# A change to a kernel

A Trainium2 kernel in Tile. Each change is traced through the code before it is run; then its result is given, and at the end why.

## The reference

~~~python
import jax, jax.numpy as jnp
from jax import lax
import numpy as np
D_MODEL = 1024
BATCH = 1
SEQ = 2048
DEPTH = 1
GRID_W = 64
N_HEADS = 8
N_KV_HEADS = 2
HEAD_DIM = 64
GQA_GROUP = N_HEADS // N_KV_HEADS
ATTN_WIDTH = N_HEADS * HEAD_DIM
KV_WIDTH = N_KV_HEADS * HEAD_DIM
LRU_WIDTH = D_MODEL - ATTN_WIDTH
LRU_BLOCKS = 8
LRU_BLOCK = LRU_WIDTH // LRU_BLOCKS
LRU_C = 8.0
LRU_CONV_W = 4
D_FF = 3 * D_MODEL
FFN_CONV_W = 3
Q_BLOCK = 128
ROPE_THETA = 10000.0
EPS = 1e-6
IN_WIDTH = ATTN_WIDTH + 2 * KV_WIDTH + 2 * LRU_WIDTH
kernel_name = "hymba_attn_rglru_convffn_encoder"
def rms_norm(x, g):
    xf = x.astype(jnp.float32)
    y = xf * lax.rsqrt(jnp.mean(xf * xf, axis=-1, keepdims=True) + EPS)
    return (y * g.astype(jnp.float32)).astype(x.dtype)
def depthwise_conv(x, w, b, left, right):
    y = lax.conv_general_dilated(
        x, w[:, None, :].astype(x.dtype), window_strides=(1,), padding=[(left, right)],
        dimension_numbers=("NWC", "WIO", "NWC"), feature_group_count=x.shape[-1])
    return y + b.astype(x.dtype)
def rope_1d(x, pos):
    d = x.shape[-1]
    inv_freq = 1.0 / (ROPE_THETA ** (jnp.arange(0, d, 2, dtype=jnp.float32) / d))
    ang = pos.astype(jnp.float32)[:, None] * inv_freq[None, :]
    cos = jnp.cos(ang)[None, :, None, :]
    sin = jnp.sin(ang)[None, :, None, :]
    xf = x.astype(jnp.float32)
    x1, x2 = xf[..., : d // 2], xf[..., d // 2:]
    return jnp.concatenate([x1 * cos - x2 * sin, x2 * cos + x1 * sin], axis=-1).astype(x.dtype)
def axial_rope(x, row, col):
    half = x.shape[-1] // 2
    return jnp.concatenate([rope_1d(x[..., :half], row), rope_1d(x[..., half:], col)], axis=-1)
def block_attention(q, k, v):
    B, S = q.shape[0], q.shape[1]
    nb = S // Q_BLOCK
    qg = q.reshape(B, nb, Q_BLOCK, N_KV_HEADS, GQA_GROUP, HEAD_DIM).transpose(1, 0, 2, 3, 4, 5)
    def one_block(qb):
        s = jnp.einsum("bqkgd,bskd->bkgqs", qb, k).astype(jnp.float32)
        p = jax.nn.softmax(s, axis=-1).astype(v.dtype)
        return jnp.einsum("bkgqs,bskd->bqkgd", p, v)
    o = lax.map(one_block, qg)
    return o.transpose(1, 0, 2, 3, 4, 5).reshape(B, S, ATTN_WIDTH)
def _linear_combine(left, right):
    a1, b1 = left
    a2, b2 = right
    return a1 * a2, a2 * b1 + b2
def rg_lru(xc, wa, ba, wx, bx, lam, reverse):
    B, S, _ = xc.shape
    xf = xc.astype(jnp.float32)
    xb = xf.reshape(B, S, LRU_BLOCKS, LRU_BLOCK)
    r = jax.nn.sigmoid(jnp.einsum("bshi,hij->bshj", xb, wa.astype(jnp.float32)) + ba.astype(jnp.float32))
    i = jax.nn.sigmoid(jnp.einsum("bshi,hij->bshj", xb, wx.astype(jnp.float32)) + bx.astype(jnp.float32))
    r = r.reshape(B, S, LRU_WIDTH)
    i = i.reshape(B, S, LRU_WIDTH)
    log_a = LRU_C * r * jax.nn.log_sigmoid(lam.astype(jnp.float32))
    a = jnp.exp(log_a)
    mult = jnp.sqrt(-jnp.expm1(2.0 * log_a))
    start = S - 1 if reverse else 0
    mult = jnp.where((jnp.arange(S) == start)[None, :, None], 1.0, mult)
    b = mult * i * xf
    _, h = lax.associative_scan(_linear_combine, (a, b), reverse=reverse, axis=1)
    return h
def setup_inputs(seed: int = 0) -> dict:
    key = jax.random.key(seed)
    ks = jax.random.split(key, 32)
    f32 = jnp.float32
    def nrm(k, shape, scale):
        return jax.random.normal(k, shape, f32) * scale
    def gain(k, shape):
        return 1.0 + 0.02 * jax.random.normal(k, shape, f32)
    def lam_init(k):
        u = jax.random.uniform(k, (DEPTH, LRU_WIDTH), f32, 0.9, 0.999)
        a = u ** (1.0 / LRU_C)
        return jnp.log(a) - jnp.log1p(-a)
    L = DEPTH
    return {
        "x": jax.random.normal(ks[0], (BATCH, SEQ, D_MODEL), f32),
        "norm1_g": gain(ks[1], (L, D_MODEL)),
        "w_in": nrm(ks[2], (L, D_MODEL, IN_WIDTH), D_MODEL ** -0.5),
        "q_norm_g": gain(ks[3], (L, HEAD_DIM)),
        "k_norm_g": gain(ks[4], (L, HEAD_DIM)),
        "lru_conv_w": nrm(ks[5], (L, LRU_CONV_W, LRU_WIDTH), LRU_CONV_W ** -0.5),
        "lru_conv_b": nrm(ks[6], (L, LRU_WIDTH), 0.01),
        "wa_f": nrm(ks[7], (L, LRU_BLOCKS, LRU_BLOCK, LRU_BLOCK), LRU_BLOCK ** -0.5),
        "ba_f": nrm(ks[8], (L, LRU_BLOCKS, LRU_BLOCK), 0.01),
        "wx_f": nrm(ks[9], (L, LRU_BLOCKS, LRU_BLOCK, LRU_BLOCK), LRU_BLOCK ** -0.5),
        "bx_f": nrm(ks[10], (L, LRU_BLOCKS, LRU_BLOCK), 0.01),
        "lam_f": lam_init(ks[11]),
        "wa_b": nrm(ks[12], (L, LRU_BLOCKS, LRU_BLOCK, LRU_BLOCK), LRU_BLOCK ** -0.5),
        "ba_b": nrm(ks[13], (L, LRU_BLOCKS, LRU_BLOCK), 0.01),
        "wx_b": nrm(ks[14], (L, LRU_BLOCKS, LRU_BLOCK, LRU_BLOCK), LRU_BLOCK ** -0.5),
        "bx_b": nrm(ks[15], (L, LRU_BLOCKS, LRU_BLOCK), 0.01),
        "lam_b": lam_init(ks[16]),
        "w_out": nrm(ks[17], (L, D_MODEL, D_MODEL), D_MODEL ** -0.5),
        "norm2_g": gain(ks[18], (L, D_MODEL)),
        "w_up": nrm(ks[19], (L, D_MODEL, 2 * D_FF), D_MODEL ** -0.5),
        "up_conv_w": nrm(ks[20], (L, FFN_CONV_W, 2 * D_FF), FFN_CONV_W ** -0.5),
        "up_conv_b": nrm(ks[21], (L, 2 * D_FF), 0.01),
        "w_down": nrm(ks[22], (L, D_FF, D_MODEL), D_FF ** -0.5),
        "final_g": gain(ks[23], (D_MODEL,)),
    }
def reference(x, norm1_g, w_in, q_norm_g, k_norm_g, lru_conv_w, lru_conv_b,
              wa_f, ba_f, wx_f, bx_f, lam_f, wa_b, ba_b, wx_b, bx_b, lam_b,
              w_out, norm2_g, w_up, up_conv_w, up_conv_b, w_down, final_g):
    B, S, _ = x.shape
    rows = S // GRID_W
    row = jnp.repeat(jnp.arange(rows, dtype=jnp.int32), GRID_W)
    col = jnp.tile(jnp.arange(GRID_W, dtype=jnp.int32), rows)
    splits = [ATTN_WIDTH, ATTN_WIDTH + KV_WIDTH, ATTN_WIDTH + 2 * KV_WIDTH,
              ATTN_WIDTH + 2 * KV_WIDTH + LRU_WIDTH]
    for l in range(DEPTH):
        h = rms_norm(x, norm1_g[l])
        z = h @ w_in[l]
        q, k, v, xr, yr = jnp.split(z, splits, axis=-1)
        q = rms_norm(q.reshape(B, S, N_HEADS, HEAD_DIM), q_norm_g[l])
        k = rms_norm(k.reshape(B, S, N_KV_HEADS, HEAD_DIM), k_norm_g[l])
        q = axial_rope(q, row, col) * (HEAD_DIM ** -0.5)
        k = axial_rope(k, row, col)
        v = v.reshape(B, S, N_KV_HEADS, HEAD_DIM)
        attn_out = block_attention(q, k, v)
        xc = depthwise_conv(xr, lru_conv_w[l], lru_conv_b[l], 2, 1)
        h_fwd = rg_lru(xc, wa_f[l], ba_f[l], wx_f[l], bx_f[l], lam_f[l], False)
        h_bwd = rg_lru(xc, wa_b[l], ba_b[l], wx_b[l], bx_b[l], lam_b[l], True)
        lru_out = ((h_fwd + h_bwd) * jax.nn.gelu(yr.astype(jnp.float32))).astype(x.dtype)
        mixed = jnp.concatenate([attn_out, lru_out], axis=-1) @ w_out[l]
        x = x + mixed
        h = rms_norm(x, norm2_g[l])
        u = depthwise_conv(h @ w_up[l], up_conv_w[l], up_conv_b[l], 1, 1)
        gate, val = jnp.split(u, 2, axis=-1)
        x = x + (jax.nn.gelu(gate) * val) @ w_down[l]
    return rms_norm(x, final_g)
_drawn_inputs = setup_inputs
def setup_inputs(seed=0):
    import zlib
    import numpy as np
    out = dict(_drawn_inputs(seed))
    spreads = {}
    factors = {'norm1_g': 4.126,
     'q_norm_g': 8.0,
     'k_norm_g': 8.0,
     'ba_f': 43.027,
     'bx_f': 40.27,
     'ba_b': 47.772,
     'bx_b': 43.629,
     'norm2_g': 11.763,
     'up_conv_b': 22.38,
     'final_g': 8.447}
    for name, (base, spread) in spreads.items():
        noise = np.random.default_rng([zlib.crc32(name.encode()), seed]).standard_normal(out[name].shape)
        drawn = base * np.exp(spread * noise) if base else spread * noise
        out[name] = __import__('jax').numpy.asarray(drawn.astype(out[name].dtype))
    for name, factor in factors.items():
        out[name] = (out[name] * factor).astype(out[name].dtype)
    return out
~~~

## The kernel

This version passes the check below. Parts that the changes do not touch are left out, as marked.

~~~python
import math
from contextlib import ExitStack
import numpy as np
import concourse.bass as bass
import concourse.tile as tile
from concourse import mybir
from concourse._compat import with_exitstack
F32 = mybir.dt.float32
F32R = mybir.dt.float32r
BF16 = mybir.dt.bfloat16
I32 = mybir.dt.int32
AF = mybir.ActivationFunctionType
ALU = mybir.AluOpType
AX = mybir.AxisListType
PSUM = bass.MemoryType.PSUM
DRAM = bass.MemoryType.DRAM
S = 2048
D = 1024
KT = 8
# ... lines 20 to 23 left out
CT = 4
FT = 24
# ... lines 26 to 31 left out
def advance(g, n):
    for _ in range(n):
        next(g, None)
def tail_part(g, n):
    for _ in range(n):
        next(g, None)
        yield
def chain(*gens):
    for g in gens:
        yield from g
def run_all(*streams):
    live = [[g, 0, n] for g, n in streams if g is not None]
    while live:
        live.sort(key=lambda s: (s[1] + 1) / s[2])
        s = live[0]
        try:
            next(s[0])
            s[1] += 1
        except StopIteration:
            live.remove(s)
# ... lines 52 to 59 left out
    for _ in main:
        pass
@with_exitstack
def block_kernel(ctx, tc, x, g1, wqkv, wxy, qkg, rope, cw, cb, wg, bg, lam, w_out, g2,
                 w_up, ucw, ucb, w_down, gf, ident, out):
    nc = tc.nc
    ACT, DVE, POOL, PE, SP = nc.scalar, nc.vector, nc.gpsimd, nc.tensor, nc.sync
    def dma(out, in_, eng=SP):
        eng.dma_start(out=raw_bits(out), in_=raw_bits(in_))
    const = ctx.enter_context(tc.tile_pool(name="const", bufs=1))
    dram = ctx.enter_context(tc.tile_pool(name="dram", bufs=1, space=DRAM))
# ... lines 71 to 81 left out
    g_d = [dram.tile([128, S], F32, name=f"g_d{f}") for f in range(FT)]
# ... lines 83 to 89 left out
        for _ in range(3):
            newton(v, y, t)
        return y
    def inv_sqrt(pool, ss, n, scale, tag):
        v = pool.tile([128, n], F32, tag=f"{tag}v", name=f"{tag}v")
        y = pool.tile([128, n], F32, tag=f"{tag}y", name=f"{tag}y")
        t = pool.tile([128, n], F32, tag=f"{tag}t", name=f"{tag}t")
        ACT.activation(out=y, in_=ss, func=AF.Sqrt, scale=scale, bias=eps_s)
        DVE.tensor_scalar(v, ss, scale, EPS, ALU.mult, ALU.add)
        DVE.reciprocal(out=y, in_=y)
        newton(v, y, t)
        return y
    def newton(v, y, t):
        DVE.tensor_tensor(out=t, in0=y, in1=y, op=ALU.mult)
        DVE.scalar_tensor_tensor(out=t, in0=t, scalar=-0.5, in1=v, op0=ALU.mult, op1=ALU.mult)
        DVE.scalar_tensor_tensor(out=y, in0=t, scalar=1.5, in1=y, op0=ALU.add, op1=ALU.mult)
    def split(hi, lo, src, e_hi, e_lo):
        if e_hi is ACT:
            ACT.activation(out=hi, in_=src, func=AF.Copy)
        elif e_hi is POOL:
            POOL.tensor_scalar(hi, src, 1.0, 1.0, ALU.mult, ALU.mult)
        else:
            DVE.tensor_copy(hi, src)
        e_lo.tensor_tensor(out=lo, in0=src, in1=f32(hi), op=ALU.subtract)
# ... lines 114 to 127 left out
    with tc.manual_schedule():
# ... lines 129 to 133 left out
        def opener(stack, side="left"):
            def pool(name, bufs, **kw):
                return stack.enter_context(tc.tile_pool(name=name, bufs=bufs, side=side, **kw))
            return pool
# ... lines 138 to 140 left out
        xp = pool("xp", 4)
# ... lines 142 to 150 left out
        rawp = pool("b_raw", 2)
        phy = ExitStack()
        wyp = opener(phy, "right")("b_wy", 1)
        xt, hT = {}, {}
# ... lines 155 to 160 left out
        def inv_rms0():
            for r in range(4):
                y = rstd1[:, r:r + 1]
                ss = t2p.tile([128, 2], F32, tag="ss", name="ss")
# ... lines 165 to 169 left out
        def prep(b, first, eng):
            for r0 in (0, 2):
                if first:
                    ss = t2p.tile([128, 2], F32, tag="ss", name="ss")
# ... lines 174 to 186 left out
        def trans(b, after, on_dve=()):
# ... lines 188 to 260 left out
        def lru_conv(s, e, b, ct):
# ... lines 262 to 264 left out
            src = lambda j: xr[b, ct][:, o + j - 2:o + j - 2 + n]
# ... lines 266 to 343 left out
        def lru_of(b):
            todo = [(s, e, {}) for s, e in pieces[b]]
            while todo:
                s, e, xcs = todo.pop(0)
                ahead = None
                if todo:
                    s2, e2, xcs2 = todo[0]
# ... lines 351 to 353 left out
        phx = ExitStack()
# ... lines 355 to 359 left out
        def load_w(ct):
            wp = wxp if ct < CT else wyp
            if ct in (2, 3):
                raw = [gyp.tile([128, 512], F32, tag="gy", name="raw").rearrange("p (a b) -> p a b", b=128)
                       for _ in range(2)]
                for j in range(2):
                    dma(out=raw[j], in_=wxy[ct][:, j * 4:j * 4 + 4, :])
            else:
                t = rawp.tile([128, KT, 128], F32, tag="raw", name="raw")
                dma(out=t, in_=wxy[ct])
                raw = [t[:, 0:4], t[:, 4:8]]
            hi = wp.tile([128, KT, 128], F32R, name=f"wx_hi{ct}")
            lo = wp.tile([128, KT, 128], F32R, name=f"wx_lo{ct}")
            wx[ct] = hi, lo
            return raw
        def split_w(ct, raw, e_hi=POOL, e_lo=POOL):
# ... lines 376 to 440 left out
        raw = [load_w(0)]
        dma(out=idn, in_=ident)
        dma(out=g1_s, in_=g1)
        raw += [load_w(ct) for ct in (1, 2, 3)]
        for t, src in ((cw_s, cw), (cb_s, cb), (lam_s, lam), (bg_s, bg), (g2_s, g2)):
# ... lines 446 to 462 left out
        raws = []
        more = iter([(slice(k, k + 2), slice(0, 512)) for k in range(0, KT, 2)]
                    + [(slice(k, k + 4), slice(512, 768)) for k in range(0, KT, 4)])
        def load_raw():
            cut = next(more, None)
            if cut:
                w = cut[1].stop - cut[1].start
                raws.append(rawp.tile([128, 1024 // w, w], F32, tag="raw", name="raw"))
# ... lines 471 to 492 left out
        with ExitStack() as ph:
            pool = opener(ph)
            wp = pool("a_w", 1)
            s1 = pool("a_s1", 1)
            sp_ = pool("a_s", 2)
# ... lines 498 to 524 left out
            def kv_proj(b, tg=None):
# ... lines 526 to 529 left out
                def mm(r, k):
# ... lines 531 to 533 left out
                    for n, (lh, rh) in enumerate(((hi, wk_hi), (hi, wk_lo), (lo, wk_hi))):
                        PE.matmul(ps[r], lhsT=lh[:, r * 128:(r + 1) * 128], rhs=rh[:, k, :],
                                  start=k == 0 and n == 0, stop=k == KT - 1 and n == 2)
                def done(r):
                    sq = s1.tile([128, 128], F32, tag="sqk", name="sq")
# ... lines 539 to 544 left out
                    DVE.tensor_tensor(out=vhl[:, r, :, 0:64], in0=vps, in1=f32(vhl[:, r, :, 64:128]), op=ALU.subtract)
                    if r == 3:
                        dma(out=v_d[b], in_=vhl)
                        zk_t[b, "y"] = inv_sqrt(sp_, ssk, 8, 1.0 / HD, "r8")
                yield from products(4, mm, done, tg)
            def to_dram(zs, d, pp=None, tp=None, via=False, fp=None):
                if tp is None:
# ... lines 552 to 554 left out
                t = (pp or sp_).tile([128, 2, 512], F32R, tag="plo" if pp else "t", name="t")
                if via:
                    f = fp or sp_.tile([128, 512], F32, tag="sq", name="tf")
                    ACT.activation(out=f, in_=tp, func=AF.Copy)
                    ACT.activation(out=t[:, 0], in_=f, func=AF.Copy)
                    POOL.tensor_tensor(out=t[:, 1], in0=f, in1=f32(t[:, 0]), op=ALU.subtract)
                else:
                    split(t[:, 0], t[:, 1], tp, ACT, DVE)
                dma(out=d.rearrange("e p q -> p e q"), in_=t)
            def k_rope(b, tab):
# ... lines 565 to 567 left out
                t2 = sp_.tile([128, 4, KV, HD], F32, tag="sq", name="t2")
# ... lines 569 to 580 left out
            def q_proj(b, tg=None):
                ssq = sp_.tile([128, 32], F32, tag="ssq", name="ssq")
                zq_t[b] = []
                ps = {}
                def mm(r, k):
# ... lines 586 to 588 left out
                    for n, (lh, rh) in enumerate(((hi, wq_hi), (hi, wq_lo), (lo, wq_hi))):
                        PE.matmul(ps[r], lhsT=lh[:, r * 128:(r + 1) * 128], rhs=rh[:, k, :],
                                  start=k == 0 and n == 0, stop=k == KT - 1 and n == 2)
                def done(r):
                    sq = sp_.tile([128, 512], F32, tag="sq", name="sq")
# ... lines 594 to 598 left out
                    zq_t[b].append(z)
                    if r % 2:
                        zq_t[b, r // 2] = (rsqrt if b == 3 else inv_sqrt)(sp_, ssq[:, r * 8 - 8:r * 8 + 8], 16, 1.0 / HD, "r16")
                yield from products(4, mm, done, tg)
            def q_post(b, tab):
                for r0 in (0, 2):
                    y = zq_t[b, r0 // 2].rearrange("p (r h o) -> p r h o", r=2, o=1)
                    zs = [zq_t[b][r].rearrange("p (h d) -> p h d", d=HD) for r in (r0, r0 + 1)]
                    t2 = [sp_.tile([128, 8, HD], F32, tag="sq", name="t2") for _ in range(2)]
                    e1 = e2 = (POOL, POOL if (b, r0) == (0, 2) else DVE)
                    for i, z in enumerate(zs):
                        e1[i].tensor_tensor(out=z, in0=z, in1=y[:, i].to_broadcast([128, 8, HD]), op=ALU.mult)
                    for i, e in enumerate(e2):
# ... lines 612 to 615 left out
                    for i, z in enumerate(zs):
# ... lines 617 to 626 left out
            def idle(n):
                for _ in range(n):
# ... lines 629 to 637 left out
            ps_k = None
# ... lines 639 to 643 left out
            phr.close()
            rpool = opener(phk, "right")
            kvp = rpool("c_kv", 1)
            kc_ = rpool("c_k", 1)
            qp = rpool("c_q", 3)
            zps.append(opener(phz, "right")("a_z2", 4))
            phq = ExitStack()
            ps_k = opener(phq, "right")("a_pk", 2, space=PSUM)
            hpx.append(opener(phh)("a_hx", 1))
# ... lines 653 to 713 left out
            for b in (2, 1):
                weave(q_proj(b, trans(b, b - 1)), 16,
                      (chain(k_rope(b + 1, tabs[b + 1]), k_out(b + 1), q_post(b + 1, tabs[b + 1])), 4, 0, 16))
# ... lines 717 to 720 left out
            phq.close()
            ps_mx = opener(phk, "right")("c_pmx", 1, space=PSUM)
            ps_k = None
            load_q(0)
            load_q(1)
            weave(kv_proj(0, trans(0, None)), 16,
                  (chain(k_rope(1, tabs[1]), k_out(1), q_post(1, tabs[1])), 4, 0, 12))
# ... lines 728 to 730 left out
            weave(q_proj(0), 16, (k_rope(0, tabs[0]), 1, 0, 1), (chain(k_out(0), load_k(0), q_out(1)), 6, 3, 8),
                  (pre, 4, 2, 6), (pre, 4, 9, 16), (post, 1, 10, 11))
            advance(post, 1)
            max_row(0)
            run_all((pre, 4))
            phh.close()
        phx.close()
        ph1.close()
        phw = ExitStack()
        pool = opener(phw)
# ... lines 741 to 744 left out
        wo_hi = wop.tile([128, KT, D], F32R, name="wo_hi")
        wo_lo = wop.tile([128, KT, D], F32R, name="wo_lo")
        stb = wop.tile([128, CT], F32, name="stb")
        def split_wo():
            for k in range(KT):
                raw = lp.tile([128, D], F32, tag="l", name="raw")
                dma(out=raw, in_=w_out[:, k, :])
                yield
                ACT.activation(out=wo_hi[:, k, :], in_=raw, func=AF.Copy)
                yield
                for j in range(4):
                    cols = slice(j * 256, j * 256 + 256)
                    POOL.tensor_tensor(out=wo_lo[:, k, cols], in0=raw[:, cols], in1=f32(wo_hi[:, k, cols]),
                                       op=ALU.subtract)
# ... lines 759 to 763 left out
        def mix_parts(v):
            cols = slice(v * 256, (v + 1) * 256)
            def load(ct):
                t = lp.tile([128, 4, 256], F32, tag="l", name="l")
                dma(out=t, in_=lru_d[ct][:, :, cols])
                return t
            def parts(pool, src, t):
                m = mix_tile(pool, t)
                hi, lo = m[:, 0:256], m[:, 256:512]
                split(hi, lo, src, ACT, DVE)
                return hi, lo
            ld = [load(0), load(1)]
            c, half = divmod(v, 2)
            early = ops_[-1] is not lp
            if early:
# ... lines 779 to 791 left out
            for ct in (0, 1):
                lru_part(ct)
                ld.append(load(ct + 2))
                yield
            if not early:
# ... lines 797 to 805 left out
            if early:
# ... lines 807 to 810 left out
        with ExitStack() as ph:
            pool = opener(ph)
# ... lines 813 to 817 left out
            ps_ab = pool("c_pab", 1, space=PSUM)
            ps_s = pool("c_ps", 2, space=PSUM)
# ... lines 820 to 831 left out
            def prob(m):
                if m >= 8 * NU:
                    return
                ps = sps.pop(m)
# ... lines 836 to 840 left out
            def prob_lo(m):
                p, p_hi = pfs.pop(m)
                p_lo = plp.tile([128, 2, 512], F32R, tag="plo", name="plo")
                DVE.tensor_tensor(out=p_lo, in0=p, in1=f32(p_hi), op=ALU.subtract)
# ... lines 845 to 853 left out
            def pv_lo(m):
                u, i = divmod(m, 8)
                p_hi, p_lo = probs.pop(m)
# ... lines 857 to 863 left out
            def finish(u):
# ... lines 865 to 870 left out
                else:
                    pool = fp if half else fp2
                    e = pool.tile([128, 512], F32, tag=f"a{half}", name="fa")
                    z = pool.tile([128, 512], F32, tag=f"b{half}", name="fb")
                ACT.activation(out=e, in_=pa.pop(u), func=AF.Copy)
                yield
                ACT.activation(out=z[0:65], in_=pb.pop(u), func=AF.Copy)
# ... lines 878 to 888 left out
                e0, y, z0 = parts.pop((c, p))
# ... lines 890 to 916 left out
            def attention():
# ... lines 918 to 921 left out
                for m in range(8 * NU):
# ... lines 923 to 934 left out
                    for g in ends:
                        next(g, None)
                    if m in LATE:
                        next(late)
                    if m == LATE[-1] + 1:
                        phz.close()
                        fp2 = opener(phk, "right")("c_f2", 2)
# ... lines 942 to 956 left out
                pv_lo(m - 1)
                for g in ends:
                    yield from g
                yield from finish(NU - 1)
            att = attention()
            advance(att, 40)
            run_all((split_wo(), 48), (tail_part(att, 212), 212))
            run_all((att, 10), (mix_parts(2 * NB - 1), 7))
        phk.close()
        phb, pht, phs, phf = ExitStack(), ExitStack(), ExitStack(), ExitStack()
        pool = opener(phb)
        ops_.append(pool("d_o", 1))
        mlps[0] = pool("d_ml0", 1)
# ... lines 970 to 976 stand in the diff
        phx = ExitStack()
        axp = opener(phx, "right")("e_ax", 1)
        rpool = opener(pht, "right")
        xp = rpool("d_x", 5)
        hs = rpool("d_hs", 4)
# ... lines 982 to 988 stand in the diff
                dma(out=xt[n], in_=x[n * 128:(n + 1) * 128, :])
        def emit_out(v):
            ss = sp_.tile([128, 2], F32, tag="ss", name="ss")
            x1t[v] = []
            for r in range(2):
                n0 = 2 * v + 1 - r
                rows = slice((1 - r) * 128, (2 - r) * 128)
                ps = [ps_m.tile([128, 512], F32, tag="po", name="po") for _ in range(2)]
                x1 = xt.pop(n0)
                for i in range(2):
                    n = 0
                    for k in (4, 5, 6, 7, 0, 1, 2, 3):
                        hi, lo = mix[v, k]
                        for lh, rh in ((hi, wo_hi), (hi, wo_lo), (lo, wo_hi)):
                            PE.matmul(ps[i], lhsT=lh[:, rows], rhs=rh[:, k, i * 512:(i + 1) * 512],
                                      start=n == 0, stop=n == 23)
                            n += 1
                        if k % 2:
                            yield
                    cols = slice(i * 512, i * 512 + 512)
                    DVE.tensor_tensor(out=x1[:, cols], in0=ps[i], in1=x1[:, cols], op=ALU.add)
                junk = sp_.tile([128, D], BF16, tag="junk", name="junk")
                ACT.activation(out=junk, in_=x1, func=AF.Square, accum_out=ss[:, r:r + 1])
# ... lines 1012 to 1018 stand in the diff
            w = 3
            a, y, b, rr = (hs.tile([128, 512], F32, tag="st", name="fl") for _ in range(4))
            sc = sp_.tile([128, 8], F32, tag="sc", name="sc")
            dma(out=sc, in_=sig_d[w].rearrange("h (p q) -> (h p) q", q=8))
            for half in range(2):
                rows = slice(half * 64, half * 64 + 64)
                for i, t in enumerate((a, y, b)):
                    dma(out=t[rows], in_=last_d[half, i * 64:i * 64 + 64])
            yield
            DVE.reciprocal(out=sc, in_=sc)
            POOL.tensor_tensor(out=a, in0=a, in1=y, op=ALU.add)
            POOL.tensor_tensor(out=a, in0=a, in1=b, op=ALU.add)
            yield
# ... lines 1032 to 1035 left out
            yield
            POOL.tensor_tensor(out=a, in0=a, in1=rr, op=ALU.mult)
            yield
            dma(out=o_d[0][3], in_=a)
        def emit_h2(v):
            src = x1t.pop(v)
            for k0 in range(0, KT, 2):
                tp = ps_t[-1].tile([128, 2, 256], F32, tag="tp", name="tp")
                for j in range(2):
                    for r in range(2):
                        PE.transpose(tp[:, j, (1 - r) * 128:(2 - r) * 128],
                                     src[r][:, (k0 + j) * 128:(k0 + j + 1) * 128], idn)
                t = hs.tile([128, 2, 256], F32, tag="st", name="st")
                ACT.activation(out=t[:, 0], in_=tp[:, 0], func=AF.Copy, scale=g2_s[:, k0:k0 + 1])
# ... lines 1050 to 1061 stand in the diff
                raw = rawp.tile([128, KT, 128], F32, tag="raw", name="raw")
# ... lines 1063 to 1102 stand in the diff
            yield s2, POOL
            POOL.tensor_tensor(out=a21, in0=a11, in1=a21, op=ALU.subtract)
# ... lines 1105 to 1130 stand in the diff
                next(last, None)
            h2_ = emit_h2(v + 1) if v + 1 < NV else iter(())
            advance(nxt, 1)
            advance(out_, 2)
# ... lines 1135 to 1146 stand in the diff
            else:
                nxt = iter(())
# ... lines 1149 to 1171 stand in the diff
            for n, (lh, rh) in enumerate(((whi, hi), (whi, lo), (wlo, hi))):
                PE.matmul(ps, lhsT=lh, rhs=rh, start=start and n == 0, stop=stop and n == 2, skip_group_check=more)
# ... lines 1174 to 1218 stand in the diff
        def copy(out, ps):
            ACT.activation(out=out, in_=ps, func=AF.Copy)
# ... lines 1221 to 1256 stand in the diff
            load_w(i + 2)
            b = {}
            for slot, j in enumerate((0, 1, 2, 3, 4, 5, 6)):
                own = {4: 0, 5: 3, 6: 2}.get(j, j)
                ps = b[j] = bank(own) if own == j else b[own]
# ... lines 1262 to 1354 stand in the diff
                    t = x1s[c, r] = xp.tile([128, D], F32, tag="x", name="x1_t")
                    dma(out=t, in_=x1_d[c][r])
            def down(n, r):
                c, f = units[n]
                if f == 0:
                    po[r] = [ps_d.tile([128, 512], F32, tag=f"o{r}{j}", name="po") for j in range(2)]
                g, w = gw[n]
                rows = slice(r * 128, (r + 1) * 128)
                for j in range(2):
                    cols = slice(j * 512, (j + 1) * 512)
                    for m, (a, b) in enumerate(((0, 0), (0, 1), (1, 0))):
                        PE.matmul(po[r][j], lhsT=g[:, a, rows], rhs=w[:, b, cols], start=f == 0 and m == 0,
                                  stop=f == FT - 1 and m == 2)
            def finish_rows(c, r):
                d = x1s.pop((c, r))
                end = (c, r) == (0, 3)
                s2 = se.tile([128, 2], F32, tag="s2", name="s2")
                junk = se.tile([128, D], BF16, tag="junk", name="junk")
                for j in range(2):
                    cols = slice(j * 512, (j + 1) * 512)
                    DVE.tensor_tensor(out=d[:, cols], in0=po[r][j], in1=d[:, cols], op=ALU.add)
                    if end:
                        ACT.activation(out=junk[:, cols], in_=d[:, cols], func=AF.Square, accum_out=s2[:, j:j + 1])
                if end:
                    DVE.tensor_tensor(out=s2[:, 0:1], in0=s2[:, 0:1], in1=s2[:, 1:2], op=ALU.add)
                else:
                    ACT.activation(out=junk, in_=d, func=AF.Square, accum_out=s2[:, 0:1])
                y = se.tile([128, 1], F32, tag="r1", name="r1")
                ACT.activation(out=y, in_=s2[:, 0:1], func=AF.Sqrt, scale=1.0 / D, bias=eps_s)
                yield
                DVE.reciprocal(out=y, in_=y)
                n = 2 if end else 1
                for j in range(n):
                    cols = slice(j * D // n, (j + 1) * D // n)
                    DVE.scalar_tensor_tensor(out=d[:, cols], in0=d[:, cols], scalar=y, in1=gf_s[:, cols],
# ... lines 1390 to 1396 stand in the diff
                c = units[n0][0]
                for r in range(4):
                    for n in range(n0, n0 + HELD):
                        down(n, r)
                    if r < HELD:
                        prep(n0 + HELD + r)
                for n in range(n0 + HELD, n0 + FT - HELD):
                    prep(n + HELD)
                    for r in range(4):
                        down(n, r)
                    if n == n0 + 8:
                        load_x1(c)
                for r in range(4):
                    for n in range(n0 + FT - HELD, n0 + FT):
                        down(n, r)
                    if r < HELD:
                        prep(n0 + FT + r)
                    now = finish_rows(c, r)
                    next(now)
                    for _ in last:
                        pass
                    last = now
            for _ in last:
                pass
# ... lines 1421 to 1428 left out
def kernel(**inputs):
# ... lines 1430 to 1435 left out
    heads = lambda m: m.reshape(D, -1, HD)[:, :, perm].reshape(D, -1)
    ktile = lambda m: m.reshape(KT, 128, -1).transpose(1, 0, 2)
    col = lambda v, n: v.reshape(n, 128).T
    wqkv = ktile(np.concatenate([heads(w[:, :AW]), heads(w[:, AW:AW + KW]), w[:, AW + KW:AW + 2 * KW]], 1))
    wxy = w[:, AW + 2 * KW:].reshape(KT, 128, 2 * CT, 128).transpose(2, 1, 0, 3)
    wg = np.zeros((128, 4, CT, 128), np.float32)
    bg = np.zeros((128, 4, CT), np.float32)
    for g, (m, bias) in enumerate((("wa_f", "ba_f"), ("wx_f", "bx_f"), ("wa_b", "ba_b"), ("wx_b", "bx_b"))):
        for ct in range(CT):
            for hh in range(2):
                rows = slice(hh * 64, hh * 64 + 64)
                wg[rows, g, ct, rows] = a[m][0, 2 * ct + hh]
        bg[:, g, :] = a[bias][0].reshape(CT, 128).T
    arrays = {
        "x": a["x"][0],
        "g1": col(a["norm1_g"][0], KT),
# ... lines 1452 to 1461 left out
        "g2": col(a["norm2_g"][0], KT),
        "w_up": a["w_up"][0].reshape(KT, 128, 2 * FT, 128).transpose(2, 1, 0, 3),
        "ucw": a["up_conv_w"][0].reshape(3, 2 * FT, 128).transpose(2, 1, 0),
        "ucb": col(a["up_conv_b"][0], 2 * FT),
        "w_down": a["w_down"][0].reshape(FT, 128, D),
        "gf": a["final_g"].reshape(1, D),
# ... lines 1468 to 1471 left out
    for name, v in arrays.items():
        v = np.ascontiguousarray(v)
        feed[f"in_{name}"] = v
        args.append(nc.dram_tensor(f"in_{name}", v.shape, mybir.dt.from_np(v.dtype), kind="ExternalInput").ap())
    args.append(nc.dram_tensor("out_0", (S, D), F32, kind="ExternalOutput").ap())
# ... lines 1477 to 1479 left out
    return r.results[0]["out_0"].reshape(1, S, D)
~~~

## The check

Each version is built for the chip and then run in the instruction-level simulator with its race detector on. The run must end, and the outputs must be finite and agree with the reference within bounds. A version can fail by a data race, a semaphore race, a deadlock, NaN or inf, wrong values, a read of memory that it has not written, or a refusal by the build. The simulator fills memory that was never written with NaN and refuses most reads of bytes that still belong to an earlier tile. Tile gives a tile its slot at its first write; tiles of one tag take their slots in the order in which the code first writes them, while other ready work may be reordered; a deadlock over slots is found when the kernel is built. The race detector takes semaphore waits and drains, with what follows from them, as order. Queue order serves between TensorE's matmuls and transposes, except in the row-tile case below; on another engine it does not order a compute instruction's write after an earlier compute instruction's read, whatever the distance. It also counts as data races, when nothing orders them, two engines on one PSUM bank and 32-partition quadrant, reads included; two matmuls from different row tiles of one tiling mode into one bank and quadrant; and two Pool instructions in which different Q7 cores both read or both write the same 16 partitions, the cores being counted from each operand's start partition. A wait on an engine's compute instruction covers its earlier compute instructions. Most reads of SBUF or PSUM bytes last written under another tensor's name are refused, padding included.

## Change 1, to the kernel above

~~~diff
--- before.py
+++ after.py
@@ -970,7 +970,7 @@
         mps[0] = pool("d_m0", 1)
         ps_m = pool("d_pm", 4, space=PSUM)
         rpool = opener(phf, "right")
-        fkp = {0: rpool("e_f0", 1)}
+        fkp = [rpool("e_f0", 1)]
         tbp = [rpool("e_b", 1)]
         tap = rpool("e_s", 1)
         rawp = rpool("e_raw", 3)
@@ -982,7 +982,7 @@
         sp_ = rpool("d_s", 2)
         ps_t = [opener(phs, "right")("d_pt", 4, space=PSUM)]
         NV = 2 * NB
-        xt, x1t = {}, {}
+        xt, x1t, sums = {}, {}, {}
         def load_x(n):
             if n >= 0:
                 xt[n] = xp.tile([128, D], F32, tag="x", name="x_t")
@@ -1012,7 +1012,11 @@
                 dma(out=x1_d[n0 // 4][n0 % 4], in_=x1, eng=ACT)
                 x1t[v].append(x1)
                 yield
-            y = inv_sqrt(sp_, ss, 2, 1.0 / D, "r2")
+            sums[v] = ss
+            if v:
+                scale_rows(v)
+        def scale_rows(v):
+            y = inv_sqrt(sp_, sums.pop(v), 2, 1.0 / D, "r2")
             for r in range(2):
                 ACT.activation(out=x1t[v][r], in_=x1t[v][r], func=AF.Copy, scale=y[:, r:r + 1])
         def finish_last():
@@ -1050,12 +1054,12 @@
                 DVE.tensor_scalar(t[:, 1], tp[:, 1], g2_s[:, k0 + 1:k0 + 2], None, ALU.mult)
                 dma(out=h2_d[v // 2][:, k0:k0 + 2, v % 2 * 256:v % 2 * 256 + 256], in_=t)
                 yield
-        steps = [(h, f) for h in (1, 0) for f in range(FT)]
-        raws, fa, fb = {}, {}, {}
+        steps = [(1, f) for f in range(FT)] + [(0, f) for f in range(FT - 1, -1, -1)]
+        raws, fa, fb, got = {}, {}, {}, {}
         def flat(t):
             return t.rearrange("p a b -> p (a b)")
         def load_w(i):
-            if i >= len(steps):
+            if i >= len(steps) or i == FT:
                 return
             raws[i] = []
             for t in (steps[i][1], FT + steps[i][1]):
@@ -1063,40 +1067,43 @@
                 dma(out=raw, in_=w_up[t])
                 raws[i].append(flat(raw))
         def load_b(h, k):
-            pool = tbp[k % len(tbp)]
-            got = []
+            got[h, k] = []
             for kk in (k, k + 4):
                 for c in (2 * h, 2 * h + 1):
-                    t = pool.tile([128, 512], F32, tag=f"b{len(got)}", name="b")
+                    t = tbp[SETS[h][k]].tile([128, 512], F32, tag=f"b{len(got[h, k])}", name="b")
                     dma(out=t, in_=h2_d[c][:, kk, :])
-                    got.append(t)
-            return got
-        def b_forms(h, k, got=None):
-            b11, b12, b21, b22 = got or load_b(h, k)
-            yield
+                    got[h, k].append(t)
+        ORDER = (0, 5, 2, 4, 3, 1, 6)
+        SETS = {1: (0, 0, 1, 0), 0: (0, 1, 0, 1)}
+        def b_forms(h, k):
+            b11, b12, b21, b22 = got.pop((h, k))
             t3 = tbp[0].tile([128, 512], F32, tag="t3", name="t3")
             def form(j, src, e_lo):
-                t = fkp[min(k, 1)].tile([128, 2, 512], F32R, tag=f"f{j}{k}", name="fb")
+                t = fkp[k].tile([128, 2, 512], F32R, tag=f"f{j}{k}", name="fb")
                 split(t[:, 0], t[:, 1], src, ACT, e_lo)
                 fb[j, k] = t
+            DVE.tensor_tensor(out=t3, in0=b22, in1=b12, op=ALU.subtract)
             form(0, b11, DVE)
-            POOL.tensor_tensor(out=t3, in0=b22, in1=b12, op=ALU.subtract)
-            form(5, b22, DVE)
+            yield
+            POOL.tensor_tensor(out=b12, in0=b12, in1=b11, op=ALU.subtract)
+            form(5, b22, POOL)
+            yield
             form(2, t3, DVE)
-            POOL.tensor_tensor(out=b12, in0=b12, in1=b11, op=ALU.subtract)
+            yield
+            DVE.tensor_tensor(out=b11, in0=t3, in1=b11, op=ALU.add)
             form(4, b21, POOL)
             yield
-            DVE.tensor_tensor(out=b22, in0=t3, in1=b11, op=ALU.add)
-            form(1, b22, DVE)
             form(3, b12, DVE)
             yield
-            DVE.tensor_tensor(out=b21, in0=b21, in1=b22, op=ALU.subtract)
+            DVE.tensor_tensor(out=b21, in0=b21, in1=b11, op=ALU.subtract)
+            form(1, b11, DVE)
+            yield
             form(6, b21, POOL)
             yield
-        def a_tmp(i, keep=False):
+        def a_srcs(i):
             g, v = raws.pop(i)
             a11, a12, a21, a22 = g[:, 0:512], g[:, 512:1024], v[:, 0:512], v[:, 512:1024]
-            s1, s2 = (tap.tile([128, 512], F32, tag=f"s{n}", name="s") for n in range(2))
+            s1, s2, s4 = (tap.tile([128, 512], F32, tag=f"s{n}", name="s") for n in (1, 2, 4))
             POOL.tensor_tensor(out=s1, in0=a21, in1=a22, op=ALU.add)
             yield a11, DVE
             POOL.tensor_tensor(out=s2, in0=s1, in1=a11, op=ALU.subtract)
@@ -1105,26 +1112,32 @@
             yield a21, DVE
             yield s1, POOL
             yield a12, DVE
-            s4 = tbp[0].tile([128, 512], F32, tag="t3", name="s4") if keep else a12
             POOL.tensor_tensor(out=s4, in0=a12, in1=s2, op=ALU.subtract)
             yield s4, DVE
             yield a22, POOL
         first = []
         def a_first():
-            for j, (src, e_lo) in enumerate(a_tmp(0, True)):
+            for j, (src, e_lo) in enumerate(a_srcs(0)):
                 t = axp.tile([128, 2, 128], F32R, tag=f"x{j}", name="ax")
                 split(t[:, 0], t[:, 1], src[:, 0:128], ACT, e_lo)
                 first.append((src, e_lo, t))
+                yield
         for n in (15, 14):
             load_x(n)
         nxt = mix_parts(NV - 2)
         next(nxt)
+        more = iter(())
         for v in range(NV - 1, -1, -1):
             out_ = emit_out(v)
             if v == NV - 2:
                 last = finish_last()
             advance(nxt, 1)
             advance(out_, 1)
+            if v == 2:
+                more = b_forms(1, 0)
+            if v == 1:
+                more = a_first()
+            advance(more, 2)
             advance(nxt, 1)
             run_all((tail_part(nxt, 4), 4), (tail_part(out_, 6), 6))
             if v < NV - 1:
@@ -1135,12 +1148,15 @@
             advance(nxt, 1)
             advance(out_, 1)
             advance(h2_, 2)
+            advance(more, 2)
             advance(out_, 1)
             if v < NV - 1:
                 next(last, None)
             load_x(2 * v - 1)
             advance(h2_, 2)
-            advance(out_, 5)
+            advance(out_, 2)
+            advance(more, 4)
+            advance(out_, 3)
             nxt = mix_parts(v - 2) if v > 1 else None
             if nxt:
                 next(nxt)
@@ -1149,23 +1165,22 @@
             for _ in out_:
                 pass
             load_x(2 * v - 2)
+            if v == 3:
+                load_b(1, 0)
+                load_w(0)
             if v == 2:
-                run_all((b_forms(1, 0), 4))
-                load_w(0)
-            if v == 1:
-                a_first()
+                load_b(1, 1)
         phs.close()
         phb.close()
+        phw.close()
         phu = ExitStack()
         pool = opener(phu)
-        ps_k = pool("e_pk", 1, space=PSUM)
+        ps_k = opener(phf)("e_pk", 1, space=PSUM)
         ps_t.append(opener(pht, "right")("e_pt", 1, space=PSUM))
         banks = {}
         def bank(j):
             banks[j] = ps_k.tile([128, 512], F32, tag=f"b{j}", name="pu")
             return banks[j]
-        for j in (4, 5, 6, 0, 1, 2, 3):
-            bank(j)
         def mms(i, j, k, ps, start, stop, more=False):
             whi, wlo = fa[i][j](k)
             hi, lo = fb[j, k][:, 0], fb[j, k][:, 1]
@@ -1174,45 +1189,66 @@
         def cut(t):
             return lambda k: (t[:, 0, k * 128:k * 128 + 128], t[:, 1, k * 128:k * 128 + 128])
         def by_tile(i, k):
-            if k == 0 and i:
-                for j in range(7):
+            for j in ORDER:
+                if k == 0:
                     bank(j)
-            for j in range(7):
                 mms(i, j, k, banks[j], k == 0, k == 3)
+                yield j
+        def run(g):
+            for _ in g:
+                pass
         fa[0] = [cut(t) for _, _, t in first]
-        by_tile(0, 0)
-        for _ in emit_h2(0):
+        run(by_tile(0, 0))
+        fkp.append(pool("e_f1", 1))
+        for _ in b_forms(1, 1):
             pass
-        pht.close()
-        phw.close()
-        pool = opener(phu)
-        fkp[1] = pool("e_f1", 1)
         ap = pool("e_a", 9)
-        yp = pool("e_y", 1)
-        cp = pool("e_c", 1)
-        yg, yv = (yp.tile([128, D + 4], F32, name=f"y{t}") for t in range(2))
-        ug, uv = (yp.tile([128, D + 1], F32, name=f"u{t}") for t in range(2))
-        p1, u2, xs = (yp.tile([128, 512], F32, name=f"p{t}") for t in range(3))
-        ucw_s = cp.tile([128, 2 * FT, 3], F32, name="ucw_s")
-        ucb_s = cp.tile([128, 2 * FT], F32, name="ucb_s")
-        sv = cp.tile([128, FT, 2, 2], F32, name="sv")
-        dma(out=ucw_s, in_=ucw)
-        dma(out=ucb_s, in_=ucb)
         for j, (src, e_lo, _) in enumerate(first):
             t = ap.tile([128, 2, 512], F32R, tag="a", name="fa")
             split(t[:, 0, 128:512], t[:, 1, 128:512], src[:, 128:512], ACT, e_lo)
             fa[0][j] = cut(t)
+        scale_rows(0)
+        tbp.append(pool("e_b2", 1))
+        load_b(1, 2)
+        load_b(1, 3)
+        fkp.append(pool("e_f2", 1))
+        h2_ = emit_h2(0)
+        for n, j in enumerate(by_tile(0, 1)):
+            if n > 2:
+                next(h2_)
+        pht.close()
+        phx.close()
+        fkp.append(pool("e_f3", 1))
+        rpool = opener(phy := ExitStack(), "right")
+        yp = rpool("e_y", 1)
+        cp = rpool("e_c", 1)
+        yg, yv = (yp.tile([128, D + 4], F32, name=f"y{t}") for t in range(2))
+        ug, uv = (yp.tile([128, D + 1], F32, name=f"u{t}") for t in range(2))
+        u2 = yp.tile([128, 512], F32, name="u2")
+        ucw_s = cp.tile([128, 2 * FT, 3], F32, name="ucw_s")
+        ucb_s = cp.tile([128, 2 * FT], F32, name="ucb_s")
+        sv = cp.tile([128, FT, 2, 2], F32, name="sv")
+        load_w(1)
+        dma(out=ucw_s, in_=ucw)
+        dma(out=ucb_s, in_=ucb)
         for t in (yg, yv):
             POOL.memset(t[:, 0:1], 0.0)
             POOL.memset(t[:, D + 1:D + 4], 0.0)
         def a_forms(i):
             if i >= len(steps):
                 return
+            if i == FT:
+                fa[i] = fa[i - 1]
+                return
             fa[i] = []
-            for src, e_lo in a_tmp(i):
+            srcs = a_srcs(i)
+            now = next(srcs)
+            while now:
+                then = next(srcs, None)
                 t = ap.tile([128, 2, 512], F32R, tag="a", name="fa")
-                split(t[:, 0], t[:, 1], src, ACT, e_lo)
+                split(t[:, 0], t[:, 1], now[0], ACT, now[1])
                 fa[i].append(cut(t))
+                now = then
                 yield
         def add(out, a, ps):
             DVE.tensor_tensor(out=out, in0=ps, in1=a, op=ALU.add)
@@ -1221,36 +1257,52 @@
         g1c, g2c, v1c, v2c = (t[:, o:o + 512] for t in (yg, yv) for o in (1, 513))
         def out_by_tile():
             b = dict(banks)
-            copy(p1, b[0])
-            add(u2, p1, b[1])
-            add(xs, u2, b[2])
-            add(v2c, xs, b[3])
+            copy(u2, b[0])
+            copy(g1c, b[0])
+            yield
+            yield
+            yield
+            add(g1c, g1c, b[4])
+            yield
+            yield
+            add(u2, u2, b[1])
+            add(v2c, u2, b[2])
+            add(v1c, u2, b[2])
+            add(v2c, v2c, b[3])
             add(g2c, u2, b[3])
             yield
             add(g2c, g2c, b[5])
-            add(g1c, p1, b[4])
-            add(v1c, xs, b[6])
+            add(v1c, v1c, b[6])
             yield
         def conv(i):
             h, f = steps[i]
             w = D if h else D + 1
-            for t, y in enumerate((yg, yv)):
+            def taps(t, y, u, o):
+                DVE.scalar_tensor_tensor(out=u[:, 0:w], in0=y[:, o:o + w], scalar=ucw_s[:, t * FT + f, o:o + 1],
+                                         in1=u[:, 0:w], op0=ALU.mult, op1=ALU.add)
+            def middle(t, y, u):
+                ch = t * FT + f
                 if h:
                     ACT.activation(out=sv[:, f, t, :], in_=y[:, 1:3], func=AF.Copy)
                 else:
                     ACT.activation(out=y[:, D + 1:D + 3], in_=sv[:, f, t, :], func=AF.Copy)
-            for t, (y, u) in enumerate(((yg, ug), (yv, uv))):
-                ch = t * FT + f
                 ACT.activation(out=u[:, 0:w], in_=y[:, 1:1 + w], func=AF.Identity, scale=ucw_s[:, ch, 1:2],
                                bias=ucb_s[:, ch:ch + 1])
-                for o in (0, 2):
-                    DVE.scalar_tensor_tensor(out=u[:, 0:w], in0=y[:, o:o + w], scalar=ucw_s[:, ch, o:o + 1],
-                                             in1=u[:, 0:w], op0=ALU.mult, op1=ALU.add)
-                if t == 0:
-                    ACT.activation(out=u[:, 0:w], in_=u[:, 0:w], func=AF.Gelu_apprx_tanh)
-                yield
+            middle(1, yv, uv)
+            yield
+            taps(1, yv, uv, 0)
+            taps(1, yv, uv, 2)
+            yield
+            middle(0, yg, ug)
+            taps(0, yg, ug, 0)
+            yield
+            taps(0, yg, ug, 2)
+            yield
+            ACT.activation(out=ug[:, 0:w], in_=ug[:, 0:w], func=AF.Gelu_apprx_tanh)
+            yield
             DVE.tensor_tensor(out=ug[:, 0:w], in0=ug[:, 0:w], in1=uv[:, 0:w], op=ALU.mult)
-            dma(out=g_d[f][:, 1025 * h:1025 * h + (w - h)], in_=ug[:, h:w])
+            yield
+            dma(out=g_d[f][:, 1025 * h:1025 * h + (w - h)], in_=ug[:, h:w], eng=ACT)
             yield
         def step(i, before):
             nxt = a_forms(i + 1)
@@ -1262,93 +1314,88 @@
                 for k in range(4):
                     mms(i, j, k, ps, own == j and k == 0, own == j and k == 3, own != j)
                 if slot == 1:
-                    copy(p1, b[0])
+                    copy(u2, b[0])
                 if slot == 2:
-                    add(u2, p1, b[1])
+                    add(u2, u2, b[1])
+                next(before, None)
                 if slot == 3:
-                    add(xs, u2, b[2])
+                    add(v2c, u2, b[2])
                 if slot == 4:
-                    add(v2c, xs, b[3])
+                    add(v2c, v2c, b[3])
                 if slot == 5:
                     copy(g1c, b[0])
                 if slot == 6:
                     add(g2c, u2, b[3])
-                next(before, None)
                 next(nxt, None)
-            for _ in before:
-                pass
+            run(before)
             def rest():
                 add(v1c, u2, b[2])
                 yield from conv(i)
             return rest()
         def step_by_tile(i, before, made, rows=None):
             nxt = a_forms(i + 1)
-            got = {}
-            if rows is not None:
-                got = {k: load_b(rows, k) for k in range(2)}
             for k in range(made, 4):
-                by_tile(i, k)
-                next(before, None)
-                if k < made + 2:
-                    next(nxt, None)
-                if rows is not None:
-                    for _ in b_forms(rows, k, got[k]):
+                forms = b_forms(rows, k) if rows is not None else iter(())
+                if k == 3:
+                    run(before)
+                    run(nxt)
+                    out = None
+                for j in by_tile(i, k):
+                    if k == 3:
+                        out = out or out_by_tile()
+                        next(out)
+                    elif j % 2:
                         next(before, None)
-                    if k < 2:
-                        got[k + 2] = load_b(rows, k + 2)
-                else:
-                    next(before, None)
-            for g in (before, nxt):
-                for _ in g:
-                    pass
+                        next(nxt, None)
+                    next(forms, None)
+                run(forms)
+                if rows is not None and k < 2:
+                    load_b(rows, k + 2)
+            run(out)
             load_w(i + 2)
-            left = chain(out_by_tile(), conv(i))
-            next(left)
-            return left
-        load_w(1)
-        for k in (1, 2, 3):
-            for _ in b_forms(1, k):
-                pass
-        left = step_by_tile(0, iter(()), 1)
-        phx.close()
-        tbp.append(opener(phf, "right")("e_b2", 1))
+            return conv(i)
+        for k in (2, 3):
+            run(b_forms(1, k))
+        left = step_by_tile(0, iter(()), 2)
         for i in range(1, len(steps)):
+            if i == FT - 2:
+                load_b(0, 0)
+                load_b(0, 1)
             if i == FT - 1:
                 left = step_by_tile(i, left, 0, 0)
-            elif i == len(steps) - 1:
-                left = step_by_tile(i, left, 0)
             else:
                 left = step(i, left)
-        for _ in left:
-            pass
         phu.close()
-        phf.close()
         with ExitStack() as ph:
             pool = opener(ph)
+            gp = pool("f_g", 6)
+            wp = pool("f_w", 6)
             grp = pool("f_gr", 3)
             wrp = pool("f_wr", 3)
-            gp = pool("f_g", 6)
-            wp = pool("f_w", 6)
-            xp = pool("f_x", 6)
-            se = pool("f_s", 2)
-            cp = pool("f_c", 1)
-            ps_d = pool("f_pd", 1, space=PSUM)
-            gf_s = cp.tile([128, D], F32, name="gf_s")
             units = [(c, f) for c in range(NB - 1, -1, -1) for f in range(FT)]
-            gw, x1s, po = {}, {}, {}
+            gw, x1s, po, rw = {}, {}, {}, {}
             HELD = 3
+            def load(n, early=False):
+                c, f = units[n]
+                if early:
+                    wraw = flat(rawp.tile([128, KT, 128], F32, tag="raw", name="wraw"))
+                    graw = tbp[0].tile([128, 512], F32, tag=f"b{n}", name="graw")
+                else:
+                    wraw = wrp.tile([128, D], F32, tag="w", name="wraw")
+                    graw = grp.tile([128, 512], F32, tag="g", name="graw")
+                dma(out=wraw, in_=w_down[f])
+                dma(out=graw, in_=g_d[f][:, c * 512:(c + 1) * 512])
+                rw[n] = wraw, graw
             def prep(n):
                 if n >= len(units):
                     return
-                c, f = units[n]
-                graw = grp.tile([128, 512], F32, tag="g", name="graw")
-                wraw = wrp.tile([128, D], F32, tag="w", name="wraw")
-                dma(out=wraw, in_=w_down[f])
-                dma(out=graw, in_=g_d[f][:, c * 512:(c + 1) * 512])
+                if n not in rw:
+                    load(n)
+                wraw, graw = rw.pop(n)
                 g = gp.tile([128, 2, 512], F32R, tag="g", name="dg")
                 w = wp.tile([128, 2, D], F32R, tag="w", name="dw")
+                split(g[:, 0], g[:, 1], graw, ACT, POOL)
                 split(w[:, 0], w[:, 1], wraw, ACT, DVE)
-                split(g[:, 0], g[:, 1], graw, ACT, POOL)
                 gw[n] = g, w
             def load_x1(c):
                 for r in range(4):
@@ -1390,7 +1437,18 @@
                                              op0=ALU.mult, op1=ALU.mult)
                     dma(out=out[c * 512 + r * 128:c * 512 + (r + 1) * 128, cols], in_=d[:, cols])
             for n in range(HELD):
+                load(n, True)
+            for n in range(HELD):
                 prep(n)
+                next(left)
+            run(left)
+            phy.close()
+            phf.close()
+            xp = pool("f_x", 6)
+            se = pool("f_s", 2)
+            cp = pool("f_c", 1)
+            ps_d = pool("f_pd", 1, space=PSUM)
+            gf_s = cp.tile([128, D], F32, name="gf_s")
             dma(out=gf_s, in_=gf.to_broadcast([128, D]))
             last = iter(())
             for n0 in range(0, len(units), FT):
~~~

### Trace

**Step 1. Hunks in order.**
- `fkp` becomes a list.
- `scale_rows(v)` splits the rms scaling from `emit_out`; for v=0 it runs later (`sums`).
- `steps` runs f backwards for h=0; `load_w` skips i==FT.
- `load_b`/`b_forms` go through `got`, `SETS` and per-k pools; the forms follow `ORDER`.
- `a_srcs` gains tag s4; `a_first` becomes a generator.
- `more` is woven into the v loop; loads move earlier.
- `phw` closes earlier; `e_pk` moves to `phf`; e_f1, e_f2, e_f3, e_b2 open in turn on the left; e_y and e_c move right.
- `out_by_tile`, `conv`, `step` and `step_by_tile` are reordered; p1 and xs disappear.
- The last phase preloads three units from `rawp`/`tbp[0]` before `phf` closes.

**Step 2. The v loop.** `advance(more, 2)`, `advance(more, 2)`, `advance(more, 4)` give 8 per v. `b_forms` has 7 yields, so 8 advances finish it in v=2; `a_first` has 7 sources and finishes in v=1. Is `h2_d` complete when `load_b(1, 0)` runs at the end of v=3? It reads chunks 2 and 3, made by `emit_h2(4..7)`. `emit_h2(4)` runs in v=3 and gets 2+2 nexts; each of its four k0 values issues its DMA before its yield. All four are traced, so Tile orders the reads after them. `load_b(1, 1)` at the end of v=2 reuses tbp[0] b0–b3 after all readers in `b_forms(1, 0)`.

**Step 3. `scale_rows(0)`.** `sums[0]` lies in `d_s`, the x1 tiles in `d_x`, both in `pht`. It runs before `emit_h2(0)` and before `pht.close()`. `emit_h2(0)` is stepped at n=3..6, four nexts, so all eight k slices of its rows reach `h2_d[0]`, read much later by `load_b(0, …)`.

**Step 4. Algebra of `b_forms`.** Old: f1=t3+b11, f3=b12−b11, f6=b21−f1. New: t3=b22−b12, then b12−=b11, then b11=t3+b11 after `form(0, b11, DVE)`, f3 from b12, b21−=b11 after form 4 has read b21, f1 from b11. Values match. Overwrites follow their earlier reads in code, and Tile tracks the cross-engine ones.

**Step 5. `a_srcs` with lookahead.** `a_forms` takes `then` before splitting `now`. While a11 waits, s2 is made; while s2 waits, a21 is overwritten, which is not s2; while a12 waits, s4 goes to its own tile, no longer a12. No pending source is damaged. `first` keeps sources for the 128:512 split; those run before `load_w(1)` and `a_forms(1)` claim the slots.

**Step 6. Slots of `ap` in step 0.** There are 9 slots and fa[0] holds 7. At k=2, j=5, 3, 1 call `next(nxt)` three times, and at k=3 `run(nxt)` writes the rest, before the k=3 matmuls in code. Does the third tile's write, on ACT, wait for something behind it? It needs a release by `mms(0, j, 3)` on PE. Those matmuls need fb[j,3], made by `run(b_forms(1, k))` beforehand, and banks already owned; the k=2 matmuls ahead of them need fb[j,2], also made. PE waits on nothing ACT issues after the blocked split, so there is no cycle. `step` has the same shape: `load_w(i + 2)` puts two raw tiles into three slots while two still await `a_forms(i+1)`, and that SP wait too is met by later code on other engines.

**Step 7. Step 23 with new rows.** After each `mms` j, `next(forms)` rewrites fb. Forms come as 0,5,2,4,3,1,6, equal to `ORDER`, so each new f{j}{k} follows the old one's last matmul. Banks: `rest()` of step 22 reads old b[2] at its first next, on j=5; the new bank 2 starts with j=2, afterwards. Banks 0 and 3 were last read in slots 5 and 6. `load_b(0,2)` uses pool 0 after k=0's forms, `load_b(0,3)` pool 1 after k=1's.

**Step 8. `fa[FT] = fa[FT-1]`.** steps[23]=(1,23), steps[24]=(0,23): same weights. `load_w(24)` returns, and `a_forms(24)` touches no raws. Step 23's `load_w(25)` feeds step 24's `a_forms(25)`.

**Step 9. `out_by_tile`.** Seven nexts: 1 copies b0; 4 (j=4) adds b4; 6 (j=1) uses b1, b2, b3, all stopped by then; 7 (j=6) adds b5 and b6. Sums: g1=b0+b4, g2=b0+b1+b3+b5, v1=b0+b1+b2+b6, v2=b0+b1+b2+b3, as before. `run(before)` finishes the previous conv first.

**Step 10. `step` against `conv`.** Before slot 3 writes v2c, `before` has had four nexts: yv taps end at the second, yg taps at the fourth. Slot 5 writes g1c later. `rest` reads u2 at slot 0, before slot 1 copies into it. The conv boundary columns and `sv` indices are unchanged; `sv[:, f]` is indexed by f, so reverse order is harmless. A DMA issued from ACT is HWDGE.

**Step 11. Space and PSUM.** At the steady state: left 3×28672 + 36864 + 8192 = 131072; right 28672+10240+6144+12288 = 57344, e_y 4×4128+2048 = 18560, e_c 1152. Total 208128 plus const. The old state: 86016+36864+22656+1152+28672+10240+4096+12288+8192 = 210176 plus the same const, so the new one is 2048 smaller. While `pht` is open: about 200064. The v loop gains 2048 from the third s tag; its other pools are left out, so that total cannot be formed. PSUM: 7 + 1 banks, then 8 after `phf.close()`.

**Step 12. Lifetimes and tail.** Right stack: phf, phx, pht close as pht, phx, then phy opens, then phy, phf close: nested. `phu` closes before `left` finishes, but `rest` and conv use only phy tiles and `e_pk` in `phf`. Early loads use raw (three slots) and tbp[0] b0–b2, units c=3, f=0..2, whose g_d columns were written in h=1. Left 90 KiB plus right 75 KiB fits.

**Step 13. Weighing.** No fault is established. The riskiest new access is the `ap` write ahead of its releasing matmuls in step 0, closed by fb[j,3] being made first in `run(b_forms(1, k))`. The v-loop space remains unseen. The forecast is a pass.

Verdict before the run: it passes the check (chance of passing: 80 in 100).

### Result

The version passed the check. It also gave the right result on a Trainium2 chip.

## Why change 1 passed

A near version produced NaN or inf:

~~~text
NonfiniteError: h2_d2_91 has 32768 nan elements, 50%
~~~

From that version to this one:

~~~diff
--- before.py
+++ after.py
@@ -1134,7 +1134,7 @@
             advance(nxt, 1)
             advance(out_, 1)
-            if v == 3:
+            if v == 2:
                 more = b_forms(1, 0)
-            if v == 2:
+            if v == 1:
                 more = a_first()
             advance(more, 2)
@@ -1166,8 +1166,8 @@
                 pass
             load_x(2 * v - 2)
-            if v == 4:
+            if v == 3:
                 load_b(1, 0)
                 load_w(0)
-            if v == 3:
+            if v == 2:
                 load_b(1, 1)
         phs.close()
~~~

The easiest place to break is the early load of the h=1 operands. `load_b(1, 0)` reads `h2_d[c][:, kk, :]` for c = 2 and 3, all 512 columns, and those come from `emit_h2(4)` to `emit_h2(7)`. Iteration v runs `emit_h2(v + 1)`, so the last of the four, `emit_h2(4)`, is traced in v=3. Its two `advance(h2_, 2)` calls cover the four k0 values, each of which issues its `dma(out=h2_d[v // 2]...` before the `yield`. `if v == 3:` places the load after them, so the dependency is tracked.

The near version had `if v == 4:`. By then only `emit_h2(5)` to `emit_h2(7)` had run, and columns 0:256 of `h2_d[2]`, which `emit_h2(4)` fills, had no writer yet. One `kk` slice is 128 × 512 = 65536 elements, and the unwritten half is 128 × 256 = 32768. That is exactly the message's "32768 nan elements, 50%" on `h2_d2_91`.

The deciding rule comes from Tile's tracking and the check: a read of DRAM scratch depends on a write only if that write is traced earlier, and memory never written holds NaN.

The trace in hindsight. The forecast was right. Step 2 decided it: it asked whether `h2_d` is complete at the end of v=3, named `emit_h2(4..7)` as the writers and counted 2+2 nexts. The near run confirms that loading one iteration earlier breaks it. The list in step 1 puts `e_b2` last, while the code opens it before `e_f2` and `e_f3`, which changes nothing in the argument. Step 13 ranks the `ap` slot write as the riskiest access; the near run points to the load of step 2 instead. The pass settles what step 11 left open, the v-loop space with the third s tag, whose other pools are left out, and the slot waits of step 6.

To carry over. When a load of DRAM scratch is moved earlier in a software-pipelined loop, list every producer call that fills the columns it reads and check that the last of them, here one iteration behind the loop index, is traced before the load.
